# A change to a kernel

A Trainium2 kernel in raw Bass. Each change is traced through the code before it is run; then its result is given, and at the end why.

## The inputs

From the reference program:

~~~python
D_MODEL = 1024
BATCH = 1
SEQ = 512
DEPTH = 2
CTX_LEN = 256
GRID_W = 64
HEAD_DIM = 64
N_HEADS = D_MODEL // HEAD_DIM
CONV_CH = D_MODEL // 2
FOURIER_CH = D_MODEL // 2
FOURIER_GROUP = 64
CONV_WIDTH = 3
WIN_ROWS = 8
WIN_COLS = 16
D_FF = 4 * D_MODEL
N_MOD = 6
EPS = 1e-6
N_META = 16
BLOCK = 128
META_PAD = BLOCK - N_META
ROPE_THETA = 10000.0
NORM_EPS = 1e-6
NEG_INF = -1e30
SWA_HEADS = D_MODEL // (2 * HEAD_DIM)
SWA_KV_HEADS = SWA_HEADS // 4
SWA_GROUP = SWA_HEADS // SWA_KV_HEADS
SWA_WINDOW = 128
SWA_WIDTH = SWA_HEADS * HEAD_DIM
SWA_KV_WIDTH = SWA_KV_HEADS * HEAD_DIM
CONV_CHANNELS = D_MODEL // 2
CONV_WIDTH_2 = 31
CONV_LN_EPS = 1e-5
SB_HEADS = D_MODEL // HEAD_DIM
SB_WIDTH = SB_HEADS * HEAD_DIM
AB_SPLITS = (SWA_WIDTH, SWA_KV_WIDTH, SWA_KV_WIDTH, SWA_WIDTH, 2 * CONV_CHANNELS, CONV_CHANNELS)
AB_IN = sum(AB_SPLITS)
AB_MIX = SWA_WIDTH + CONV_CHANNELS
SB_SPLITS = (SB_WIDTH, SB_WIDTH, SB_WIDTH, SB_WIDTH)
SB_IN = sum(SB_SPLITS)
def setup_inputs(seed=0):
    out = dict(first_inputs(seed))
    for name, value in second_inputs(seed + 1).items():
        if name != "x":
            out[name + "_2"] = value
    return out
def setup_inputs(seed=0):
    import zlib
    import numpy as np
    out = dict(_drawn_inputs(seed))
    spreads = {}
    factors = {'norm_mix_g': 3.977,
     'norm_mlp_g': 17.908,
     'na_q_g': 200.0,
     'na_k_g': 200.0,
     'na_rpb': 200.0,
     'ab_sinks_2': 200.0,
     'ab_conv_ln_b_2': 200.0,
     'meta_tokens_2': 5.068,
     'ab_pre_norm_2': 40.083,
     'ab_conv_b_2': 64.0,
     'ab_conv_ln_g_2': 64.0,
     'ab_post_norm_2': 64.0,
     'sb_pre_norm_2': 56.862,
     'sb_post_norm_2': 64.0,
     'ctx': 6.788,
     'c_ctx': 6.223,
     'na_w_qkv': 5.338,
     'na_w_out': 5.375}
    for name, (base, spread) in spreads.items():
        noise = np.random.default_rng([zlib.crc32(name.encode()), seed]).standard_normal(out[name].shape)
        drawn = base * np.exp(spread * noise) if base else spread * noise
        out[name] = __import__('jax').numpy.asarray(drawn.astype(out[name].dtype))
    for name, factor in factors.items():
        out[name] = (out[name] * factor).astype(out[name].dtype)
    return out
~~~

## The kernel

This version passes the check below. Parts that the changes do not touch are left out, as marked.

~~~python
from contextlib import ExitStack
import numpy as np
import concourse.bass as bass
from concourse import mybir
F32 = mybir.dt.float32
F32R = mybir.dt.float32r
ALU = mybir.AluOpType
ACT = mybir.ActivationFunctionType
AX_X = mybir.AxisListType.X
P = 128
D = 1024
KT_D = D // P
NX = 512
NC = 256
NM = 16
N1 = NX + NC
N2 = NX + NM
HD = 64
# ... lines 19 to 30 left out
SW = 776
# ... lines 32 to 107 left out
TILE = {key: i for i, key in enumerate(TILES)}
# ... lines 109 to 113 left out
def _groups():
# ... lines 115 to 159 left out
        for c in range(1, CHUNKS):
            up(layer, c)
            down(layer, c - 1)
        down(layer, CHUNKS - 1)
    norm(1)
    mlp(0)
    norm(2)
    for i in range(16):
# ... lines 168 to 177 stand in the diff
    mlp(1)
    norm(4)
    for i in range(22):
        g(("in3", i))
        if i == 14:
            g("v3")
        if 9 <= i < 14:
            g(("rot", i - 9))
# ... lines 186 to 200 left out
GROUP = {key: i for i, key in enumerate(GROUPS)}
SIDE_SLOT = ("q", "k0", "k1", "g")
SIDE = [(kind, m) for m in range(KT_D) for kind in (SIDE_SLOT if m + 1 < KT_D else ("g",))]
SIDE_AT = {key: i for i, key in enumerate(SIDE)}
SIDE_BANK = 7
NH = (NX + NM) // 2
# ... lines 207 to 209 left out
SW_AT = {key: i for i, key in enumerate(SW_ITEMS)}
# ... lines 211 to 241 left out
def _con():
    at = 0
    for name, n in (("ident", P), ("mean", P), ("lnmean", P), ("headmean", P), ("rot", P), ("namask", 96),
# ... lines 245 to 254 left out
def build(nc, stream, xT, ctxT, metaT, vecs, consts, d64, ropes, rpb, out):
    with ExitStack() as ctx:
        def sb(name, shape, dt=F32, scope=ctx):
            return scope.enter_context(nc.sbuf_tensor(name, shape, dt))
        def sem(name):
            return ctx.enter_context(nc.semaphore(name))
# ... lines 261 to 266 left out
        S = sb("S", [P, 4 * SW])
# ... lines 268 to 275 left out
        S0, S1, S2, S3 = (S[:, i * SW:(i + 1) * SW] for i in range(4))
# ... lines 277 to 279 left out
        def c_(name):
            at, width = CON[name]
            return con[:, at:at + width]
        with ExitStack() as s:
            HH1 = sb("HH1", [P, KT_D, N1], F32R, s)
            with ExitStack() as s2:
                sb("below_first_rows", [P, 4, N1], F32, s2)
                first_rows = sb("first_rows", [P, 4, 512], F32, s2)
            HL1 = sb("HL1", [P, KT_D, N1], F32R, s)
            with ExitStack() as s2:
                ADA0 = sb("ADA0", [P, ADA_FIRST, TW], F32, s2)
            with ExitStack() as s2:
                sb("below_ring", [P, 4, N1], F32, s2)
                ring0 = sb("ring0", [P, 2, TW], F32, s2)
            GH1 = sb("GH1", [P, KT_D, N1], F32R, s)
            with ExitStack() as s2:
                sb("below_rows", [P, 4, N1], F32, s2)
                ada_acc0 = sb("ada_acc0", [P, 4, 512], F32, s2)
            GL1 = sb("GL1", [P, KT_D, N1], F32R, s)
            with ExitStack() as s2:
                ada_acc1 = sb("ada_acc1", [P, 4, 512], F32, s2)
                ring1 = sb("ring1", [P, 2, TW], F32, s2)
            FT = sb("FT", [P, 4, N1], F32, s)
            sb("beside_ada", [P, ADA_FIRST * TW - 2 * KT_D * N1 - 4 * N1], F32, s)
            D64 = sb("D64", [P, 2 * P], F32, s)
            cond = sb("cond", [P, KT_D, 32], F32, s)
            ada_rows = sb("ada_rows", [P, 512], F32, s)
        with ExitStack() as s:
            with ExitStack() as s2:
                QT1 = sb("QT1", [P, KT_D, NX], F32, s2)
            OH2 = sb("OH2", [P, KT_D, NX], F32R, s)
            with ExitStack() as s2:
# ... lines 312 to 317 stand in the diff
                HL2 = sb("HL2", [P, KT_D, N1], F32R, s2)
            V1s = sb("V1s", [P, 3, D], F32, s)
            QS1 = sb("QS1", [P, 2, 2, NX], F32R, s)
            KS1 = sb("KS1", [P, 2, 2, N1], F32R, s)
            NAP = sb("NAP", [P, 3, 2, 512], F32, s)
            NAPT = sb("NAPT", [P, 2, 2, 512], F32, s)
        with ExitStack() as s:
            HH3 = sb("HH3", [P, KT_D, NX], F32R, s)
# ... lines 326 to 328 left out
        with ExitStack() as s:
# ... lines 330 to 350 left out
        with ExitStack() as s:
            with ExitStack() as s2:
                HH5 = sb("HH5", [P, KT_D, N2], F32R, s2)
                HL5 = sb("HL5", [P, KT_D, N2], F32R, s2)
# ... lines 355 to 367 left out
        def pair(g):
            q, kind = g % 4, GROUPS[g][0]
            flat = ps[:, 2 * q:2 * q + 2, :].rearrange("p b n -> p (b n)")
            half2 = kind in ("in3", "rot", "out3", "k4")
            return flat[:, 512 - N2 // 2:512 + N2 // 2] if half2 else flat
# ... lines 373 to 411 left out
        def sem(name):
            return ctx.enter_context(nc.semaphore(name))
# ... lines 414 to 430 left out
        ps_full = sems("ps_full", 4)
        ps_free = sems("ps_free", 4)
# ... lines 433 to 445 left out
        zpad_set = sem("zpad_set")
        z_done = sem("z_done")
        conv_step = sem("conv_step")
        ay_done = sem("ay_done")
        mix_hi = sem("mix_hi")
        mix_ready = sem("mix_ready")
        u_hi = sem("u_hi")
        hid_hi = sem("hid_hi")
# ... lines 454 to 459 stand in the diff
        qk_hi = sem("qk_hi")
        qk_lo = sem("qk_lo")
        side_full = sem("side_full")
        side_hi = sem("side_hi")
        side_free = sem("side_free")
        v_shift = sem("v_shift")
        bias_in = sems("bias_in", 2)
        bias_done = sem("bias_done")
# ... lines 468 to 518 left out
        def turn(index, q=None, step=0):
            return index // 4 if q is None else index // 4 + (step // 4) * q
        def tile_turn(n, q=None, step=0):
            return turn(n - ADA_ALL, q, step)
# ... lines 523 to 533 left out
        def wait_x(eng, r, j):
# ... lines 535 to 538 left out
            else:
                eng.wait_ge(ps_free[X_GROUP[r](j) % 4], turn(X_GROUP[r](j)) + 1)
# ... lines 541 to 564 left out
        def last_group(n):
# ... lines 566 to 572 left out
            if kind in ("q1", "k1"):
                return GROUP["qk1", i + 8 * (kind == "k1")]
# ... lines 575 to 577 left out
        def _(sp):
# ... lines 579 to 586 left out
            def load_weights(n):
# ... lines 588 to 591 left out
                if n == ADA_IN1:
                    g = GROUP["dft1", 5]
                    sp.wait_ge(ps_full[g % 4], turn(g) + 1)
# ... lines 595 to 635 left out
            for w in range(4):
                for t in range(6):
                    g = GROUP["v1", w, t]
                    sp.wait_ge(ps_free[g % 4], turn(g) + 1)
# ... lines 640 to 655 left out
        def _(pool):
            def split(n):
                slot = n % 4
                pool.wait_ge(hi_done[slot], tile_turn(n) + 1)
                nc.gpsimd.tensor_tensor(WL[:, slot, :], raw[:, slot, :], WH[:, slot, :].bitcast(F32),
                                        ALU.subtract).then_inc(lo_done[slot], 1)
# ... lines 662 to 675 left out
            def rotate(i):
                g = GROUP["rot", i]
                pool.wait_ge(ps_full[g % 4], turn(g) + 1)
# ... lines 679 to 681 left out
                pool.wait_ge(ps_free[g % 4], turn(g) + 1)
# ... lines 683 to 723 left out
        def _(act):
            AHEAD = 3
            def upper(n, q=None, st=0, sg=0):
                slot = n % 4
                act.wait_ge(raw_loaded[slot], 16 * tile_turn(n, q, st) + 16)
                if n >= ADA_ALL + 4:
# ... lines 730 to 737 left out
                    else:
                        g = last_group(n - 4)
                        act.wait_ge(ps_full[g % 4], turn(g, q, sg) + 1)
                nc.scalar.activation(WH[:, slot, :], raw[:, slot, :], ACT.Copy).then_inc(hi_done[slot], 1)
# ... lines 742 to 744 left out
            def full(g, q=None, sg=0):
                act.wait_ge(ps_full[g % 4], turn(g, q, sg) + 1)
            def free(g, q=None, sg=0):
                act.wait_ge(ps_free[g % 4], turn(g, q, sg) + 1)
            act.wait_ge(const_in, 32)
            nc.scalar.activation(sig_c[:], v("cond"), ACT.Sigmoid).then_inc(cond_sig, 1)
            nc.scalar.activation(ROOT[:, 0:1], c_("eps"), ACT.Sqrt)
            def root(g, n):
                full(g)
                for rows, a, b in token_parts(n):
                    ins = nc.scalar.activation(ROOT[0:rows, a:b], pair(g)[0:rows, a:b], ACT.Sqrt, bias=c_("eps")[0:rows])
                ins.then_inc(ps_free[g % 4], 1)
            def square(r, j):
# ... lines 758 to 761 left out
                dst = (S0, S1)[j % 2] if j else S2
                nc.scalar.activation(dst[:, 0:n], XT[:, j, 0:n], ACT.Square).then_inc(sq_done, 1)
            def norm(r, squared=0, after_squares=lambda: None):
# ... lines 765 to 770 left out
                for j in range(KT_D):
                    act.wait_ge(tn_done, KT_D * r + j + 1)
                    t = (S0, S1)[j % 2]
                    if NORM_MOD[r] is None:
                        nc.scalar.activation(hh[:, j, 0:n], t[:, 0:n], ACT.Copy).then_inc(h_hi, 1)
# ... lines 776 to 785 left out
            for i in range(16):
                ahead(TILE["in1", i])
                g = GROUP["in1", i]
                if i < 4:
                    full(g)
                    nc.scalar.activation(FT[:, i, :], pair(g)[:, 0:N1], ACT.Copy).then_inc(ps_free[g % 4], 1)
                elif i % 3 == 1:
                    j = (i - 4) // 3
                    full(g)
# ... lines 795 to 798 left out
                    nc.scalar.activation(S0[:, 0:N1], pair(g)[:, 0:N1], ACT.Copy).then_inc(ps_free[g % 4], 1)
                if i >= 4 and i % 3 == 0:
                    j = (i - 4) // 3
                    act.wait_ge(ay_done, j + 1)
                    nc.scalar.activation(GH1[:, j, :], S3[:, 0:N1], ACT.Copy).then_inc(mix_hi, 1)
            for t in range(6):
                g = GROUP["dft1", t]
                full(g)
                nc.scalar.activation(HH1[:].rearrange("p j n -> p (j n)")[:, t * TW:(t + 1) * TW], pair(g),
                                     ACT.Copy).then_inc(u_hi, 1)
            for i in range(4):
                ahead(TILE["dft", i])
            Y1 = (S0, S1, S2, S3)
            def dft_upper(j):
                act.wait_ge(dft_out, j + 1)
                nc.scalar.activation(GH1[:, 4 + j, :], Y1[j][:, 0:N1], ACT.Copy).then_inc(mix_hi, 1)
            for j in range(4):
                act.wait_ge(dft_x, j + 1)
                nc.scalar.activation(Y1[j][:, NX // 2:NX], pair(GROUP["dft2", j])[:, NX // 2:NX], ACT.Copy).then_inc(dft_even, 1)
            for j in range(4):
                g = GROUP["dft2", j]
                full(g)
                nc.scalar.activation(Y1[j][:, NX + NC // 2:N1], pair(g)[:, NX + NC // 2:N1], ACT.Copy).then_inc(dft_even, 1)
# ... lines 822 to 829 left out
            def mlp_up(layer, c, q):
                n, st, sg = MLP_N[layer], MLP_T[layer], MLP_G[layer]
                for i in range(4):
                    ahead(TILE["up", layer, c, i], q, st, sg)
                    g = GROUP["up", layer, c, i]
                    full(g, q, sg)
# ... lines 836 to 840 left out
                    free(g, q, sg)
# ... lines 842 to 850 left out
            def qk_root(i):
                g, n = GROUP["qksum", i], NX if i < 8 else N1
                if i:
                    act.wait_ge(qk_done, i)
                nc.scalar.activation(S3[:, 0:n], pair(g)[:, 0:n], ACT.Sqrt, bias=c_("eps")).then_inc(ps_free[g % 4], 1)
            for i in range(16):
                n = NX if i < 8 else N1
                ahead(TILE["q1" if i < 8 else "k1", i % 8])
                g = GROUP["qk1", i]
                full(g)
                if i == 0:
                    act.wait_ge(h_ready, 3 * KT_D)
                if i >= 2:
                    act.wait_ge(qk_done, i - 1)
                nc.scalar.activation((S0, S1)[i % 2][:, 0:n], pair(g)[:, 0:n], ACT.Copy).then_inc(raw_copied, 1)
# ... lines 866 to 875 stand in the diff
                    g = GROUP["v1", w, t]
                    full(g)
# ... lines 878 to 883 stand in the diff
                nc.scalar.activation(QS1[:, m % 2, 0, :], QT1[:, m, :], ACT.Copy).then_inc(qk_hi, 1)
            def k_upper(m):
                nc.scalar.activation(KS1[:, m % 2, 0, :], KT1[:, m, :], ACT.Copy).then_inc(qk_hi, 1)
            def na_exps(k):
                act.wait_ge(nmx_done, k + 1)
                if k >= 3:
                    act.wait_ge(pt_full, k - 2)
# ... lines 891 to 893 left out
            def na_pt(k):
# ... lines 895 to 897 left out
                nc.scalar.activation(NAPT[:, k % 2], ps[:, 4:6, :], ACT.Copy).then_inc(pt_done, 1)
            def na_out(m):
                act.wait_ge(o_full, 4 * m + 4)
                nc.scalar.activation(OH2[:, m, :], ps[:, 6 + m % 2, :], ACT.Copy).then_inc(o_hi, 1)
# ... lines 902 to 927 left out
            def ln_root(h):
                act.wait_ge(sw_sfull, SW_AT["ln1", h] + 1)
                nc.scalar.activation(LN_ROOT[:, h * NH:(h + 1) * NH], ps[:, SIDE_BANK, 0:NH], ACT.Sqrt, bias=c_("lneps"))\
# ... lines 931 to 935 left out
            def ln_upper():
                act.wait_ge(ln_c, 4)
                for j in range(4):
                    nc.scalar.activation(CH[:, j, :], CV[:, j, :], ACT.Copy).then_inc(c_hi, 1)
            def pw_upper(m):
                act.wait_ge(sw_sfree, SW_AT["pw", m, 1] + 1)
                nc.scalar.activation(HH4[:, 4 + m, :], SGB[:, m, :], ACT.Copy).then_inc(mix_hi, 1)
            nc.scalar.activation(SWM[:, 0:P], c_("ident"), ACT.Copy).then_inc(mask_r, 1)
            nc.scalar.activation(SWM[:, P:3 * P], c_("swamask"), ACT.Copy).then_inc(mask_r, 1)
            for i in range(22):
                ahead(TILE["in3", i])
                g = GROUP["in3", i]
                if i in (8, 9, 10, 11, 12, 13):
                    full(g)
# ... lines 950 to 953 left out
                    nc.scalar.activation((S0, S1)[i % 2][:, 0:N2], pair(g)[:, 0:N2], ACT.Copy,
                                         scale=HD ** -0.5 if 9 <= i < 13 else 1.0).then_inc(ps_free[g % 4], 1)
                    if i == 12:
                        act.wait_ge(rope_done, 1)
                        nc.scalar.activation(KR[64:128, 1, :], KR[0:64, 0, :], ACT.Copy).then_inc(kr_swapped, 1)
                        nc.scalar.activation(KR[0:64, 1, :], KR[64:128, 0, :], ACT.Copy).then_inc(kr_swapped, 1)
                elif i >= 14:
                    full(g)
                    dst = SGA[:, i - 14, :] if i < 18 else SGB[:, i - 18, :]
                    nc.scalar.activation(dst, pair(g)[:, 0:N2], ACT.Silu).then_inc(ps_free[g % 4], 1)
                elif i % 2 == 0:
                    full(g)
# ... lines 966 to 968 left out
                    if n >= 2:
                        free(GATE_USE[n - 2])
                    nc.scalar.activation((S2, S3)[n % 2][:, 0:N2], pair(g)[:, 0:N2], ACT.Sigmoid).then_inc(ps_free[g % 4], 1)
                if i == 14:
                    g = GROUP["v3"]
                    full(g)
                    nc.scalar.activation(V3[:, 0:4, :].rearrange("p t n -> p (t n)"), pair(g)[:, 0:NX], ACT.Copy)
                    nc.scalar.activation(V3[:, 4, :], pair(g)[:, NX:NX + P], ACT.Identity, scale=c_("meta"))
                    nc.scalar.activation(V3m[:], pair(g)[0:NM, NX + P:NX + 2 * P], ACT.Copy).then_inc(ps_free[g % 4], 1)
# ... lines 978 to 995 left out
            def sw_pt(k):
# ... lines 997 to 1001 left out
                nc.scalar.activation(SW_PT[k % 2][0:q, :, 0:n], ps[0:q, 4:6, 0:n], ACT.Copy).then_inc(sw_ptd, 1)
            def sw_upper(b):
                at = slice(b * P, min(b * P + P, N2))
                act.wait_ge(sw_gated, b + 1)
                nc.scalar.activation(HH4[:, 0:4, at], QR[:, :, at], ACT.Copy).then_inc(sw_ahi, 1)
# ... lines 1007 to 1028 left out
            def post(layer):
# ... lines 1030 to 1033 left out
                for m in range(KT_D):
# ... lines 1035 to 1037 left out
                    nc.scalar.activation(y[:, m, 0:n], pair(g)[:, 0:n], ACT.Copy).then_inc(ps_free[g % 4], 1)
# ... lines 1039 to 1051 left out
            nc.scalar.activation(QS4[:, 0, 0, :], pair(GROUP["q4", 0])[:, 0:NX], ACT.Copy, scale=HD ** -0.5).then_inc(qk_hi, 1)
            full(GROUP["k4", 0])
            nc.scalar.activation(KS4[:, 0, 0, :], pair(GROUP["k4", 0]), ACT.Copy).then_inc(qk_hi, 1)
            for w in range(4):
                ahead(TILE["v4", 2 * w])
                for t in range(5):
                    g = GROUP["v4", w, t]
                    full(g)
                    to, of = V4[:, t, 256 * w:256 * w + 256], pair(g)[:, 0:256]
                    if t < 4:
                        nc.scalar.activation(to, of, ACT.Copy).then_inc(ps_free[g % 4], 1)
                    else:
                        nc.scalar.activation(to, of, ACT.Identity, scale=c_("meta")).then_inc(ps_free[g % 4], 1)
# ... lines 1065 to 1075 left out
            def sb_pt(k):
# ... lines 1077 to 1082 left out
                if b:
                    nc.scalar.activation(pt[:, 0:w + P], ps[:, 4 + e, 0:w + P], ACT.Copy).then_inc(pt_done, 2)
                else:
                    nc.scalar.activation(pt[:, 0:w], ps[:, 4 + e, 0:w], ACT.Copy).then_inc(pt_done, 1)
                    nc.scalar.activation(pt[:, w:w + P], sb_meta(k), ACT.Copy).then_inc(pt_done, 1)
            def sb_out(m):
                act.wait_ge(o_gated, m + 1)
                nc.scalar.activation(OH5[:, m, :], GO4[:], ACT.Copy).then_inc(o_hi, 1)
# ... lines 1091 to 1128 left out
        def _(dve):
            def full(g, q=None, sg=0):
                dve.wait_ge(ps_full[g % 4], turn(g, q, sg) + 1)
            def free(g, q=None, sg=0):
                dve.wait_ge(ps_free[g % 4], turn(g, q, sg) + 1)
# ... lines 1134 to 1141 left out
            def ada_products(n, q=None):
                layer, quad, kk, both, to, step = ada_tile(n)
# ... lines 1144 to 1168 left out
            def ada_cols(layer, b, q=None):
# ... lines 1170 to 1174 left out
                for h in range(2):
# ... lines 1176 to 1178 left out
                    if layer == 0:
                        to, by = (x.rearrange("p (u x e) -> p x u e", u=2, x=4)[:, 2 * h:2 * h + 2] for x in columns(32 + 16 * b, 0, 16))
# ... lines 1181 to 1184 left out
                    to, by = (x.rearrange("p (x e) -> p x e", x=2) for x in columns(8 * b + 4 * h, 8, 4))
                    nc.vector.tensor_tensor(to, sums[:, :, 0:2], by, ALU.add)
                    to, by = (x.rearrange("p (u x e) -> p x u e", u=2, x=4)[:, 2 * h:2 * h + 2, :, 0] for x in columns(32 + 16 * b, 16, 16))
                    nc.vector.tensor_tensor(to, sums[:, :, 2:4], by, ALU.add).then_inc(ps_free[g % 4], 1)
# ... lines 1189 to 1193 left out
            def first_cols(i):
# ... lines 1195 to 1197 left out
                to, bias = (x.rearrange("p (h s c) -> p h s c", h=2, s=2)[:, :, i, :] for x in (mod[0][:, 0:32], vec[:, at:at + 32]))
# ... lines 1199 to 1205 left out
            def norm_sum(r, j):
# ... lines 1207 to 1210 left out
                nc.vector.tensor_tensor(S2[:, 0:n], S2[:, 0:n], (S0, S1)[j % 2][:, 0:n], ALU.add).then_inc(sq_used, 1)
# ... lines 1212 to 1216 left out
            def norm(r):
# ... lines 1218 to 1233 left out
                def lower(j):
# ... lines 1235 to 1246 left out
                    nc.vector.scalar_tensor_tensor(o, i, mod_col(layer, sec, j, 0), h.bitcast(F32), ALU.add,
                                                   ALU.subtract).then_inc(h_ready, 1)
# ... lines 1249 to 1273 left out
            def x_update(g, m, layer, sec, n, q=None, sg=0, order=False):
                full(g, q, sg)
# ... lines 1276 to 1302 left out
            for i in range(16):
                g = GROUP["in1", i]
                j = (i - 4) // 3
                if i >= 4 and i % 3 == 2:
                    full(g)
                    free(GROUP["in1", i - 1])
# ... lines 1309 to 1317 left out
                    nc.vector.tensor_scalar(S2[:, 0:w], S1[:, 2:w + 2], v("conv3", j), None, ALU.mult)\
                      .then_inc(conv_step, 1)
                    for tap in (1, 2):
                        dve.wait_ge(conv_step, 3 * j + tap)
                        nc.vector.scalar_tensor_tensor(S2[:, 0:w], S1[:, 2 - tap:w + 2 - tap], v("conv3", 4 * tap + j),
                                                       S2[:, 0:w], ALU.mult, ALU.add).then_inc(conv_step, 1)
                if i >= 4 and i % 3 == 0:
                    full(g)
# ... lines 1326 to 1328 left out
                    nc.vector.tensor_tensor(S3[:, 0:NX], pair(g)[:, 0:NX], S2[:, 0:NX], ALU.mult)
                    nc.vector.tensor_tensor(S3[:, NX:N1], pair(g)[:, NX:N1], S2[:, NX + 1:N1 + 1], ALU.mult)\
# ... lines 1331 to 1334 left out
                    nc.vector.tensor_tensor(GL1[:, j, :], S3[:, 0:N1], GH1[:, j, :].bitcast(F32), ALU.subtract)\
# ... lines 1336 to 1343 left out
            for t in range(6):
# ... lines 1345 to 1347 left out
                nc.vector.tensor_tensor(HL1[:].rearrange("p j n -> p (j n)")[:, at], pair(g),
                                        HH1[:].rearrange("p j n -> p (j n)")[:, at].bitcast(F32), ALU.subtract)\
# ... lines 1350 to 1353 left out
            def dft_lower(j):
                dve.wait_ge(mix_hi, 4 + j + 1)
                nc.vector.tensor_tensor(GL1[:, 4 + j, :], Y1[j][:, 0:N1], GH1[:, 4 + j, :].bitcast(F32), ALU.subtract)\
                  .then_inc(dft_ready, 1)
                nc.vector.sem_inc(ps_free[GROUP["dft2", j] % 4], 1)
            def sum_and_difference(y, at, n, u):
                lo, hi = slice(at, at + n), slice(at + n, at + 2 * n)
                nc.vector.tensor_tensor(y[:, lo], u[:, lo], y[:, hi], ALU.add)
                return nc.vector.tensor_tensor(y[:, hi], u[:, lo], y[:, hi], ALU.subtract)
            Y1 = (S0, S1, S2, S3)
# ... lines 1364 to 1375 left out
            def mlp_up(layer, c, q):
                n = MLP_N[layer]
                hh, hl = hid(layer, c)
                for i in range(4):
# ... lines 1380 to 1382 left out
                    free(g, q, MLP_G[layer])
                    t, s = (S0, S1)[i % 2][:, 0:n], (S2, S3)[i % 2][:, 0:n]
# ... lines 1385 to 1387 left out
                    nc.vector.tensor_tensor(hl[:, i, 0:n], s, hh[:, i, 0:n].bitcast(F32), ALU.subtract)\
# ... lines 1389 to 1406 left out
            norm(2)
            def qk_norm(i):
                n = NX if i < 8 else N1
                g = GROUP["qksum", i]
                free(g)
                nc.vector.reciprocal(S3[:, 0:n], S3[:, 0:n]).then_inc(qk_rstd, 1)
                dve.wait_ge(qk_rstd, i + 1)
                dve.wait_ge(raw_copied, i + 1)
# ... lines 1415 to 1422 stand in the diff
                nc.vector.tensor_tensor(QS1[:, m % 2, 1, :], QT1[:, m, :], QS1[:, m % 2, 0, :].bitcast(F32), ALU.subtract)
            def k_lower(m):
                dve.wait_ge(qk_hi, 2 * m + 2)
                nc.vector.tensor_tensor(KS1[:, m % 2, 1, :], KT1[:, m, :], KS1[:, m % 2, 0, :].bitcast(F32), ALU.subtract)\
                  .then_inc(qk_lo, 1)
            def na_scores(k):
                m, t = NA_UNITS[k]
                dve.wait_ge(s_full, k + 1)
# ... lines 1431 to 1441 left out
            def na_lower(m):
                dve.wait_ge(o_hi, m + 1)
                nc.vector.tensor_tensor(OL2[:, m, :], ps[:, 6 + m % 2, :], OH2[:, m, :].bitcast(F32), ALU.subtract)\
# ... lines 1445 to 1462 left out
            def conv_tap(n):
# ... lines 1464 to 1466 left out
                if k == 0:
                    free(GATE_USE[j])
# ... lines 1469 to 1474 left out
            def rotate(i):
                g = GROUP["rot", i]
                dst = KR[:, 0, :] if i == 0 else QR[:, i - 1, :]
                full(g)
                dve.wait_ge(rope_in, 16)
                nc.vector.tensor_tensor(dst, pair(g)[:, 0:N2], rope[:, 1, :], ALU.mult).then_inc(ps_free[g % 4], 1)
            def gate(n):
                g = GATE_USE[n]
                full(g)
                free(GATE_G[n])
                nc.vector.tensor_tensor(U3[:, n, 0:N2], pair(g)[:, 0:N2], (S2, S3)[n % 2][:, 0:N2], ALU.mult)\
                  .then_inc(ps_free[g % 4], 1)
            def lower_tile(n):
                slot = n % 4
                dve.wait_ge(hi_done[slot], tile_turn(n) + 1)
                nc.vector.tensor_tensor(WL[:, slot, :], raw[:, slot, :], WH[:, slot, :].bitcast(F32), ALU.subtract)\
# ... lines 1491 to 1494 left out
            def ln_center(h):
                at = slice(h * NH, h * NH + NH)
                dve.wait_ge(sw_sfull, SW_AT["ln0", h] + 1)
                for j in range(4):
                    ins = nc.vector.tensor_tensor(CV[:, j, at], CV[:, j, at], ps[:, SIDE_BANK, 0:NH], ALU.subtract)
# ... lines 1500 to 1509 left out
            def ln_lower():
                for j in range(4):
                    dve.wait_ge(c_hi, j + 1)
                    nc.vector.tensor_tensor(CL[:, j, :], CV[:, j, :], CH[:, j, :].bitcast(F32), ALU.subtract)\
# ... lines 1514 to 1518 left out
            def pw_lower(m):
                dve.wait_ge(mix_hi, 8 + m + 1)
                nc.vector.tensor_tensor(HL4[:, 4 + m, :], SGB[:, m, :], HH4[:, 4 + m, :].bitcast(F32), ALU.subtract)\
# ... lines 1522 to 1529 left out
            def sw_scores(k):
# ... lines 1531 to 1535 left out
                else:
                    every = two[0:NM, :, 0:4 * NM + 4].rearrange("p e (m n) -> p e m n", m=4)
                    s = every[:, :, :, 0:NM]
                    mask = c_("swamask")[0:NM, 0:NM].rearrange("p (a b c) -> p a b c", a=1, b=1).broadcast_to([NM, 2, 4, NM])
# ... lines 1540 to 1553 left out
            def sw_lower(b):
                at = slice(b * P, min(b * P + P, N2))
                dve.wait_ge(sw_ahi, b + 1)
                nc.vector.tensor_tensor(HL4[:, 0:4, at], QR[:, :, at], HH4[:, 0:4, at].bitcast(F32), ALU.subtract)\
# ... lines 1558 to 1587 left out
            def post(layer):
                n, y, gain = ((N2, Y3, "post3"), (NX, Y5, "post4"))[layer]
                for m in range(1, KT_D):
# ... lines 1591 to 1593 left out
                    nc.vector.tensor_tensor(S2[:, 0:n], S2[:, 0:n], (S0, S1)[m % 2][:, 0:n], ALU.add).then_inc(y_sq_used, 1)
# ... lines 1595 to 1617 left out
            nc.vector.scalar_tensor_tensor(QS4[:, 0, 1, :], pair(g)[:, 0:NX], HD ** -0.5, QS4[:, 0, 0, :].bitcast(F32),
                                           ALU.mult, ALU.subtract).then_inc(ps_free[g % 4], 1)
# ... lines 1620 to 1625 left out
            def sb_mask(k):
                dve.wait_ge(s_full, NS + k + 1)
                s = sb_scores(k)[:, 0:P]
                nc.vector.tensor_tensor(s, s, c_("sbmask"), ALU.add).then_inc(s_biased, 1)
# ... lines 1630 to 1696 left out
        def _(pe):
            def weights(n, q=None, st=0):
                pe.wait_ge(lo_done[n % 4], tile_turn(n, q, st) + 1)
            def empty(g, q=None, sg=0):
                if g >= 4:
                    pe.wait_ge(ps_free[g % 4], turn(g, q, sg))
            def parts(slot, h):
                return ((WH[:, slot, :], h[0]), (WH[:, slot, :], h[1]), (WL[:, slot, :], h[0]))
            def column_parts(n):
                if n == N2:
                    return slice(0, N2 // 2), slice(N2 // 2, N2)
                return (slice(0, NX), slice(NX, n)) if n > NX else (slice(0, n),)
            def project(g, tile, h, n, depth=KT_D, width=P, col=0, ready=None, q=None, st=0, sg=0):
# ... lines 1710 to 1719 left out
                ins.then_inc(ps_full[g % 4], 1)
            def project_two(items, h, r, between=lambda k, part: None):
# ... lines 1722 to 1724 left out
                for k in range(KT_D):
                    for x, written, ws in ((h[0], h_hi, (WH, WL)), (h[1], h_ready, (WH,))):
                        between(k, int(x is h[1]))
                        pe.wait_ge(written, KT_D * r + k + 1)
                        for g, tile, n in items:
# ... lines 1730 to 1734 left out
                            if k == KT_D - 1 and x is h[1]:
                                ins.then_inc(ps_full[g % 4], 1)
            def plain(g, lhs, rhs, n):
                empty(g)
                for cols in column_parts(n):
                    ins = nc.tensor.matmul(pair(g)[:, cols], lhs, rhs[:, cols], start=True, stop=True)
                ins.then_inc(ps_full[g % 4], 1)
            def token_rstd(gc, g, n, rstd_ready, count, between=lambda: None):
# ... lines 1743 to 1746 left out
                ins.then_inc(ps_full[gc % 4], 1)
# ... lines 1748 to 1753 left out
                ins.then_inc(ps_full[g % 4], 1)
# ... lines 1755 to 1763 left out
            def ada_first(n):
                g = GROUP["adaf", n // 2]
                if n % 2 == 0:
                    empty(g)
# ... lines 1768 to 1772 left out
            def first_turn(i):
                g = GROUP["adaf", i]
                for n in range(2):
                    pe.wait_ge(ada_copied, 2 * i + n + 1)
                    for x in range(4):
                        at = 2 * (4 * n + x)
                        ins = nc.tensor.matmul(pair(g)[:, at:at + 2], first_rows[:, 2 * i + n, x * P:(x + 1) * P], c_("sel"),
                                               start=True, stop=True)
                ins.then_inc(ps_full[g % 4], 1)
            def ada_sums(layer, b, q=None):
                steps = 32 * (b + 1) + 4 * ADA_0 * layer
                acc = (ada_acc0, ada_acc1)[layer or b == 3]
                for h in range(2):
                    g = GROUP["adas", layer, b, h]
                    empty(g, q, MLP_G[0])
                    pe.wait_ge(acc_step, steps if q is None else steps + 32 * q)
                    for s in range(4):
                        ins = nc.tensor.matmul(pair(g)[32 * s:32 * s + 32, 0:256], c_("first"), acc[:, s, 256 * h:256 * h + 256],
                                               start=True, stop=True)
                    ins.then_inc(ps_full[g % 4], 1)
            def ada_turn(layer, b, q=None):
                for h in range(2):
                    g, rows = GROUP["adat", layer, b, h], GROUP["adas", layer, b, h]
                    empty(g, q, MLP_G[0])
                    pe.wait_ge(ps_free[rows % 4], turn(rows, q, MLP_G[0]) + 1)
                    for x in range(2):
                        ins = nc.tensor.matmul(pair(g)[:, 4 * x:4 * x + 4], ada_rows[:, (2 * h + x) * P:(2 * h + x + 1) * P], c_("sel4"),
                                               start=True, stop=True)
                    ins.then_inc(ps_full[g % 4], 1)
            def values(kind, h, w, n):
# ... lines 1803 to 1807 left out
                for t in range((n + P - 1) // P):
                    g = GROUP[kind, w, t]
                    at = min(t * P, n - P)
                    empty(g)
                    for k in range(KT_D):
                        for i, (x, rhs) in enumerate(((h[0], WH), (h[0], WL), (h[1], WH))):
# ... lines 1814 to 1817 left out
                    ins.then_inc(ps_full[g % 4], 1)
# ... lines 1819 to 1841 left out
            for i in range(4):
                g = GROUP["in1", i]
                pe.wait_ge(ps_free[g % 4], turn(g) + 1)
            for t in range(6):
                g = GROUP["dft1", t]
                empty(g)
# ... lines 1848 to 1851 left out
                ins.then_inc(ps_full[g % 4], 1)
# ... lines 1853 to 1855 left out
            for t in range(6):
                g = GROUP["dft1", t]
                pe.wait_ge(ps_free[g % 4], turn(g) + 1)
            U = [x[:].rearrange("p j n -> p (j n)").rearrange("p (t j a f) -> p t j a f", t=6, j=4, a=2) for x in H1]
            for j in range(4):
                empty(GROUP["dft2", j])
            for i in range(4):
                tile = TILE["dft", i]
                weights(tile)
                for j in range(4):
                    g = GROUP["dft2", j]
                    n, at, halves = (2 * P, 2 * P * i, (2 * (1 - i), 2 * (1 - i) + 1)) if i < 2 else (P, NX + P * (i - 2), (7 - i,))
                    for h, t in enumerate(halves):
                        for a in range(2):
                            for p, (w, u) in enumerate(parts(tile % 4, U)):
# ... lines 1871 to 1875 left out
                    elif i == 3:
                        ins.then_inc(ps_full[g % 4], 1)
# ... lines 1878 to 1903 left out
                    project(GROUP["down", layer, c, m], TILE["down", layer, c, m // 2], hid(layer, c), MLP_N[layer],
                            depth=4, width=256, col=P * (m % 2), ready=hidden if m == 0 else None,
                            q=q, st=MLP_T[layer], sg=MLP_G[layer])
                    if layer == 0 and c % 2 == 0 and m == 1:
                        ada_sums(1, c // 2, q)
                    if layer == 0 and c % 2 == 0 and m == 3:
                        ada_turn(1, c // 2, q)
# ... lines 1911 to 1919 stand in the diff
                elif i > 1:
# ... lines 1921 to 1929 stand in the diff
            QK_PARTS = ((0, 0), (0, 1), (1, 0))
            def na_s(k):
                m, t = NA_UNITS[k]
                if k >= 2:
                    pe.wait_ge(p_done, 2 * (k - 1))
                if t == 0:
                    pe.wait_ge(qk_lo, m + 1)
                at = GRID_R * NA_BASE[t]
                for to, first in ((0, at), (256, NX)):
                    for i, (a, b) in enumerate(QK_PARTS):
                        for e in range(2):
                            rows = slice(64 * e, 64 * e + 64)
                            ins = nc.tensor.matmul(ps[:, 2 * (k % 2) + e, to:to + 256], QS1[rows, m % 2, a, t * P:(t + 1) * P],
                                                   KS1[rows, m % 2, b, first:first + 256], start=(i == 0), stop=(i == 2))
                ins.then_inc(s_full, 1)
            def na_t(k):
# ... lines 1946 to 1948 left out
                for e in range(2):
                    for i in range(4):
                        ins = nc.tensor.transpose(ps[:, 4 + e, i * P:(i + 1) * P], NAP[:, k % 3, e, i * P:(i + 1) * P], c_("ident"))
                ins.then_inc(pt_full, 1)
            def na_pv(k):
# ... lines 1954 to 1959 left out
                for i in range(4):
                    n = (NA_VT[t] + (4, 5))[i]
                    for e in range(2):
                        cols = slice((2 * m + e) * HD, (2 * m + e + 1) * HD)
                        val = V1[:, n, cols] if n < 6 else V1s[:, n - 6, cols]
# ... lines 1965 to 1983 left out
            def sw_item(kind, *at):
                j = SW_AT[(kind, *at)]
                h = at[-1]
                cols = slice(h * NH, h * NH + NH)
# ... lines 1988 to 1995 left out
                for k in range(4):
                    if kind == "pw":
                        first = k * 256 + P * (at[0] % 2)
                        for i, (w, x) in enumerate(parts(TILE["pw", at[0] // 2] % 4, (CH, CL))):
                            ins = nc.tensor.matmul(o, w[:, first:first + P], x[:, k, cols], start=(k == 0 and i == 0), stop=(k == 3 and i == 2))
# ... lines 2001 to 2005 left out
                    ins = nc.tensor.matmul(o, c_("lnmean"), x[:, cols], start=(k == 0), stop=(k == 3))
                ins.then_inc(sw_sfull, 1)
            for i in range(22):
# ... lines 2009 to 2012 left out
                if i == 14:
                    g = GROUP["in3", 13]
                    pe.wait_ge(ps_free[g % 4], turn(g) + 1)
                    g = GROUP["v3"]
                    empty(g)
                    for t in range(5):
                        at = min(t * P, N2 - P)
                        nc.tensor.transpose(pair(g)[:, t * P:(t + 1) * P], S1[:, at:at + P], c_("ident"))
                    nc.tensor.transpose(pair(g)[0:NM, 5 * P:6 * P], S1[:, NX:N2], c_("ident")).then_inc(ps_full[g % 4], 1)
                if 9 <= i < 14:
                    g = GROUP["in3", i - 1]
                    pe.wait_ge(ps_free[g % 4], turn(g) + 1)
                    plain(GROUP["rot", i - 9], c_("rot"), (S0, S1)[(i - 9) % 2], N2)
            def sw_s(k):
# ... lines 2027 to 2029 left out
                if b == 4:
# ... lines 2031 to 2036 left out
                    for e in range(2):
                        sink = ps[0:NM, 2 * (k % 2) + e, 0:4 * NM + 4].rearrange("p (m n) -> p m n", m=4)[:, :, NM]
                        ins = nc.tensor.matmul(sink, c_("ident")[0:NM, 0:NM], v("sinks")[0:NM].rearrange("p (m e) -> p e m", e=2)[:, e],
# ... lines 2040 to 2050 left out
                for e in range(2):
                    ins = nc.tensor.matmul(ps[:, 2 * (k % 2) + e, w + NM:w + NM + 1], c_("ident"), v("sinks", 2 * p + e),
                                           start=True, stop=True)
                ins.then_inc(sw_full, 1)
            def sw_t(k):
# ... lines 2056 to 2059 left out
                if b == 4:
                    for e in range(2):
                        for m in range(4):
                            at = (NM + 1) * m
                            ins = nc.tensor.transpose(ps[0:NM, 4 + e, NM * m:NM * m + NM], SWP[0:NM, k % SW_BUFS, e, at:at + NM],
                                                      c_("ident")[0:NM, 0:NM])
                    ins.then_inc(sw_tf, 1)
                    return
                for e in range(2):
                    for i in range(SW_FULL[b] + 1):
                        at = min(i * P, SW_FULL[b] * P + NM - P)
                        ins = nc.tensor.transpose(ps[:, 4 + e, i * P:(i + 1) * P], SWP[:, k % SW_BUFS, e, at:at + P], c_("ident"))
                ins.then_inc(sw_tf, 1)
            def sw_pv(k):
# ... lines 2074 to 2077 left out
                if b == 4:
                    for m in range(4):
                        for e in range(2):
                            cols = slice((m // 2) * HD, (m // 2 + 1) * HD)
                            ins = nc.tensor.matmul(ps[64 * e:64 * e + 64, 6, m * NM:(m + 1) * NM], V3m[:, cols],
# ... lines 2083 to 2085 left out
                cols = slice((p // 2) * HD, (p // 2 + 1) * HD)
# ... lines 2087 to 2119 left out
            def sb_side(j, blocks):
# ... lines 2121 to 2125 left out
                cols = {"k0": slice(0, NH), "k1": slice(NH, N2)}.get(kind, slice(0, NX))
# ... lines 2127 to 2137 left out
            def sb_s(j):
# ... lines 2139 to 2144 left out
                if j == 0:
                    for part in ("q4", "k4"):
                        pe.wait_ge(ps_free[GROUP[part, 0] % 4], turn(GROUP[part, 0]) + 1)
# ... lines 2148 to 2158 left out
            def sb_t(k):
# ... lines 2160 to 2167 left out
                nc.tensor.transpose(sb_meta(k), a[:, w + NM - P:w + NM], c_("ident")).then_inc(pt_full, 1)
            def sb_pv(j):
# ... lines 2170 to 2173 left out
                for i in range(5 - b):
                    for e in range(2):
                        cols = slice((2 * m + e) * HD, (2 * m + e + 1) * HD)
# ... lines 2177 to 2303 left out
~~~

## The check

Each version is built for the chip and then run in the instruction-level simulator with its race detector on. The run must end, and the outputs must be finite and agree with the reference within bounds. A version can fail by a data race, a semaphore race, a deadlock, NaN or inf, wrong values, a read of memory that it has not written, or a refusal by the build. The simulator fills memory that was never written with NaN and refuses most reads of bytes that still belong to an earlier tile.

## Change 1, to the kernel above

~~~diff
--- before.py
+++ after.py
@@ -168,10 +168,11 @@
         g(("qk1", i))
         if i:
             g(("qksum", i - 1))
-    g(("qksum", 15))
     for v in range(4):
         for t in range(6):
             g(("v1", v, t))
+        if v == 0:
+            g(("qksum", 15))
     for m in range(KT_D):
         g(("out2", m))
     norm(3)
@@ -312,6 +313,10 @@
                 KT1 = sb("KT1", [P, KT_D, N1], F32, s2)
             OL2 = sb("OL2", [P, KT_D, NX], F32R, s)
             sb("beside_ol", [P, KT_D * (N1 - NX)], F32, s)
+            with ExitStack() as s2:
+                SQH = sb("SQH", [P, N1], F32R, s2)
+                SQL = sb("SQL", [P, N1], F32R, s2)
+                MEAN_R = sb("MEAN_R", [P, P], F32R, s2)
             V1 = sb("V1", [P, 6, D], F32, s)
             with ExitStack() as s2:
                 HH2 = sb("HH2", [P, KT_D, N1], F32R, s2)
@@ -454,6 +459,9 @@
         hid_sq = sem("hid_sq")
         hid_ready = sem("hid_ready")
         raw_copied = sem("raw_copied")
+        mean_r = sem("mean_r")
+        square_hi = sem("square_hi")
+        square_lo = sem("square_lo")
         qk_rstd = sem("qk_rstd")
         qk_done = sem("qk_done")
         qg_done = sem("qg_done")
@@ -866,10 +874,14 @@
                 if i:
                     full(GROUP["qksum", i - 1])
                 nc.scalar.activation(S2[:, 0:n], pair(g)[:, 0:n], ACT.Square).then_inc(ps_free[g % 4], 1)
+                free(g)
+                if i == 0:
+                    nc.scalar.activation(MEAN_R[:], c_("headmean"), ACT.Copy).then_inc(mean_r, 1)
+                else:
+                    nc.scalar.activation(SQH[:, 0:n], S2[:, 0:n], ACT.Copy).then_inc(square_hi, 1)
                 if i:
                     qk_root(i - 1)
             full(GROUP["qksum", 15])
-            qk_root(15)
             for w in range(4):
                 ahead(TILE["v1", 2 * w])
                 for t in range(6):
@@ -878,6 +890,8 @@
                     nc.scalar.activation(V1[:, t, 256 * w:256 * w + 256], pair(g)[:, 0:256], ACT.Copy)\
                       .then_inc(ps_free[g % 4], 1)
                 ahead(TILE["v1", 2 * w + 1])
+                if w == 0:
+                    qk_root(15)
             def q_upper(m):
                 if m >= 2:
                     act.wait_ge(s_full, 4 * (m - 1))
@@ -1415,8 +1429,14 @@
                 dst = (QT1 if i < 8 else KT1)[:, i % 8, 0:n]
                 nc.vector.scalar_tensor_tensor(dst, (S0, S1)[i % 2][:, 0:n], qg8[:] if i < 8 else v("kg"), S3[:, 0:n],
                                                ALU.mult, ALU.mult).then_inc(qk_done, 1)
+            def square_lower(i):
+                n = NX if i < 8 else N1
+                dve.wait_ge(square_hi, i)
+                nc.vector.tensor_tensor(SQL[:, 0:n], S2[:, 0:n], SQH[:, 0:n].bitcast(F32), ALU.subtract).then_inc(square_lo, 1)
             dve.wait_ge(qg_done, 1)
             for i in range(16):
+                if i < 15:
+                    square_lower(i + 1)
                 qk_norm(i)
             def q_lower(m):
                 dve.wait_ge(qk_hi, 2 * m + 1)
@@ -1911,9 +1931,19 @@
             mlp_steps(pe, 0, mlp_up, mlp_down)
             norm(2)
             def qk_sum(i):
-                g = GROUP["qk1", i]
-                pe.wait_ge(ps_free[g % 4], turn(g) + 1)
-                plain(GROUP["qksum", i], c_("headmean"), S2, NX if i < 8 else N1)
+                to = GROUP["qksum", i]
+                if i == 0:
+                    g = GROUP["qk1", 0]
+                    pe.wait_ge(ps_free[g % 4], turn(g) + 1)
+                    plain(to, c_("headmean"), S2, NX)
+                    return
+                empty(to)
+                pe.wait_ge(mean_r, 1)
+                for x, (sq, written) in enumerate(((SQH, square_hi), (SQL, square_lo))):
+                    pe.wait_ge(written, i)
+                    for cols in column_parts(NX if i < 8 else N1):
+                        ins = nc.tensor.matmul(pair(to)[:, cols], MEAN_R[:], sq[:, cols], start=(x == 0), stop=(x == 1))
+                ins.then_inc(ps_full[to % 4], 1)
             for i in range(16):
                 if i == 0:
                     project_two([(GROUP["qk1", j], TILE["q1", j], NX) for j in range(2)], (HH2, HL2), 2)
@@ -1921,9 +1951,10 @@
                     project(GROUP["qk1", i], TILE["q1" if i < 8 else "k1", i % 8], (HH2, HL2), NX if i < 8 else N1)
                 if i:
                     qk_sum(i - 1)
-            qk_sum(15)
             for w in range(4):
                 values("v1", (HH2, HL2), w, N1)
+                if w == 0:
+                    qk_sum(15)
             def all_empty(g):
                 for n in range(g - 4, g):
                     pe.wait_ge(ps_free[n % 4], turn(n) + 1)
~~~

### Trace

1. Hunks, in order.
 - `_groups`: `("qksum", 15)` moves from before all `v1` groups to after `("v1", 0, 5)`. PSUM group numbers and slots (index mod 4) from there change.
 - SBUF: `SQH`, `SQL` ([128, 768] F32R each) and `MEAN_R` ([128, 128] F32R) are opened in a scope that closes before `V1`, so they share V1's first bytes.
 - Semaphores: `mean_r`, `square_hi` and `square_lo` are added.
 - ACT loop: `free(g)` after the Square, then the copy to MEAN_R (i = 0) or SQH (i > 0). `qk_root(15)` leaves its place before the v1 loop.
 - ACT v1 loop: `qk_root(15)` comes after w = 0.
 - DVE: `square_lower(i + 1)` comes before `qk_norm(i)`.
 - PE: `qk_sum` for i > 0 is two F32R matmul passes over SQH and SQL.
 - PE: `qk_sum(15)` moves after `values("v1", ..., 0, N1)`.

2. Group numbers. Call the index of `("qksum", 14)` B. The list appends `("qk1", i)` and then `("qksum", i - 1)`, so B-3 = qk1 14, B-2 = qksum 13, B-1 = qk1 15, B = qksum 14. Next, `v1,0,0` to `v1,0,5` are B+1 to B+6, and qksum 15 is B+7. Then `v1,1,0` is B+8. PE issues in that same order: project 15, qk_sum(14), six v1 groups, qk_sum(15). The list and PE agree.

3. SBUF sizes. SQH is 3072 bytes per partition, SQL 3072 and MEAN_R 512: 6656 in all. V1 is 6 * 1024 * 4 = 24576 bytes, so the overlay fits and adds no space. V1 begins at the byte where SQH begins. `V1[:, 0, 0:256]` is therefore SQH elements 0 to 255, and `V1[:, 1, 0:256]` is elements 1024 to 1279, which is SQL elements 256 to 511. This needs a later look.

4. First trips on ACT. At i = 0 it squares qk1 0 into S2 with an increment of `ps_free`, passes `free(g)`, and writes MEAN_R. PE's `qk_sum(0)` keeps the plain fp32 path with `c_("headmean")` and waits for that same increment, which is enough for S2. At i = 1, `full(GROUP["qksum", 0])` precedes the new Square, so PE has finished with S2. SQH is then copied after `free(g)`, which orders the read of S2 behind the Square, and `square_hi` becomes 1.

5. DVE trip 0: `square_lower(1)` waits `square_hi` >= 1, writes SQL and makes `square_lo` 1, then `qk_norm(0)` waits for the root of qksum 0. ACT gives that by `qk_root(0)` right after SQH at i = 1. Could ACT at i = 2 need `qk_done` >= 1 while DVE waits for `square_hi` = 2? DVE asks for 2 only in `square_lower(2)`, after `qk_norm(0)` has raised `qk_done`. No cycle appears there.

6. Middle trip, i = 8. PE's qk_sum(7) waits `square_hi` and `square_lo` >= 7. ACT at i = 8 waits `full(GROUP["qksum", 7])` before overwriting S2 and SQH. That full follows PE's reads of SQH and SQL, hence also DVE's read of S2. DVE's `square_lower(8)` waits `square_hi` >= 8, given after that full, so SQL is free as well. The reuse of all three buffers is closed by the `full`.

7. Operands. MEAN_R and SQH are F32R written by ACT, SQL is F32R written by DVE, and the two sides of each matmul have one dtype. Column parts are at most 512 wide: 0 to 512 and 512 to 768 fall in different PSUM banks of the pair. The start flag of x = 0 in one bank therefore does not disturb the other, since the Trainium skill says a first matmul clears the written bits of its own 2 KiB bank only. `ins` after the loop is the last matmul, and matmuls complete in program order.

8. Last trip and the move. ACT at i = 15 waits for qksum 14, squares, copies SQH (`square_hi` = 15) and does `qk_root(14)`, which frees B. It next meets an unchanged line, still in front of the v1 loop: `full(GROUP["qksum", 15])`. The diff removes only `qk_root(15)` below it. The question is whether PE can reach qk_sum(15) while ACT stands there.

9. PE after qk_sum(14) enters `values("v1", ..., 0, N1)`, with (768 + 127) // 128 = 6 groups, each behind `empty(g)`, i.e. `ps_free[g % 4] >= g // 4`, which means group g-4 has been freed.
 - t = 0 to 3 need B-3, B-2, B-1 and B freed. ACT's loop frees them all.
 - t = 4 is B+5 and needs B+1, which is `v1,0,0`.
 - The printed increment for a v1 group is ACT's copy into V1, `.then_inc(ps_free[g % 4], 1)`, inside the loop `for w in range(4)`, after the waiting line.

10. Could the full be satisfied by an older count? Its threshold is turn(B+7) + 1 on slot (B+7) % 4. The previous group in that slot is B+3, `v1,0,2`, which brings the count only to turn(B+7). The last step needs qksum 15's own matmul. PE issues it only after t = 4 and t = 5, and its queue is in program order.

11. Could another engine free `v1,0,0`? DVE is at `qk_norm(15)`, whose `free(g)` awaits ACT's qk_root(15), now after w = 0. SP's printed lines on v1 only wait on `ps_free`. The weight tiles cannot help: if v1's weights are late, PE stops even earlier. So ACT waits for PE's qksum 15, and PE waits for ACT's copy of `v1,0,0`. The cycle holds on every schedule.

12. Back to step 3. V1's copies for w = 0 would overwrite parts of SQH and SQL before qk_sum(15) reads them if ACT did pass. The leftover `full` is what prevents that write, at the price of the cycle. No copy to V1 is ever executed, so this second fault stays hidden behind the stop.

13. Weighing: the loop over i runs cleanly, with S2, SQH and SQL each guarded. The ACT–PE cycle at `full(GROUP["qksum", 15])` against `empty` of `v1,0,4` is certain and comes before any V1 overwrite. The expected result is a deadlock.

Verdict before the run: it deadlocks (chance of passing: 2 in 100).

### Result

The version deadlocked.

~~~text
DeadlockException: Deadlock detected!
simulate(): machine quiescent with 43 timeline(s) still parked — deadlock:
  core 0 I-11400: parked on SemWait { wait: SyncWait { sync_type: semaphore, id: 133, ant_name: Some("ps_free1"), wait_mode: sem_ge_imm, wait_value: Some(51), wait_reg: None }, receive_overhead_ns: 29 }
  core 0 I-1141
~~~

## Trying a fix

Steps 8 to 11 found this cycle. The message parks I-11400 on `ps_free1` for 51, which fits such a slot wait, but the excerpt names no engine. Step 12's overlay fault needs mending with it: SQH and SQL must avoid w = 0's V1 columns.

~~~diff
--- before.py
+++ after.py
@@ -315,6 +315,9 @@
             sb("beside_ol", [P, KT_D * (N1 - NX)], F32, s)
             with ExitStack() as s2:
+                sb("below_sqh", [P, 256], F32, s2)
                 SQH = sb("SQH", [P, N1], F32R, s2)
+                sb("below_sql", [P, 256], F32, s2)
                 SQL = sb("SQL", [P, N1], F32R, s2)
+                sb("below_mean_r", [P, 256], F32, s2)
                 MEAN_R = sb("MEAN_R", [P, P], F32R, s2)
             V1 = sb("V1", [P, 6, D], F32, s)
@@ -882,5 +885,4 @@
                 if i:
                     qk_root(i - 1)
-            full(GROUP["qksum", 15])
             for w in range(4):
                 ahead(TILE["v1", 2 * w])
@@ -892,4 +894,5 @@
                 ahead(TILE["v1", 2 * w + 1])
                 if w == 0:
+                    full(GROUP["qksum", 15])
                     qk_root(15)
             def q_upper(m):
~~~

ACT now frees the six w = 0 groups before waiting for qksum 15. Their copies fill elements 1024t to 1024t + 255; SQH takes 256 to 1023, SQL 1280 to 2047, MEAN_R 2304 to 2431, so none overlap. The moved `full` orders w = 1 behind PE's reads. The overlay takes 9728 of V1's 24576 bytes. The remaining risk is an earlier user of the newly covered bytes or a left-out wait. Chance of passing: 88 in 100.

The patched version passed the check.

The patched version passed in the simulator, so the run bears out the moved wait and the pads together; it was not run on a chip. No run tested the pads without the move, or the move without the pads. The patch cures the fault and keeps both the reordering and the F32R passes. It gives up 3072 more bytes of V1's own space to the overlay and adds nothing to the total.

## Why change 1 failed

The rule comes from the code's own semaphores: a wait may not precede the only release its producer needs. Before the change PE issued `qk_sum(15)` ahead of every v1 group, so ACT's `full(GROUP["qksum", 15])` asked for nothing that lay behind it.

The overlay needs its own rule: bytes of an operand may be rewritten only after its last read. Before the change nothing shared V1's first bytes with the squares. A chip would hang as well, since the kernel's own semaphores form the cycle (not run).

The trace in hindsight. The verdict before the run was right. Steps 8 to 11 decided it, and their group arithmetic recounts correctly. Step 1 overstates its first hunk: only the seven groups B+1 to B+7 change numbers, and `v1,1,0` is B+8 both before and after the change.

Step 12 is false in "before qk_sum(15) reads them if ACT did pass": passing that `full` means the qksum 15 matmuls have completed, so in this version no read follows. Its last sentence is false for the same reason: no second fault is hidden behind the stop in this version. The overwrite could arise only with the wait moved or gone and the old layout kept; the patched version's pads exclude it.

Step 11's aside on late weights is a guess, because the lines in `values` that wait for them are left out. The result settles that the run stops. It does not show which engine owns the printed wait.

To carry over. When a producer is moved behind a batch that recycles slots, check that no engine waits for it before making the copies that free the slots the producer must wait for; a consumer on which those copies do not depend may keep its wait where it is. Check also that copies now made before the producer's reads do not land on its still-unread operands.
